# A change to a kernel

A Trainium2 kernel in raw Bass. Each change is traced through the code before it is run; then its result is given, and at the end why.

## The inputs

From the reference program:

~~~python
D_MODEL = 1024
BATCH = 1
SEQ = 256
DEPTH = 1
N_MIXERS = 4
NORM_EPS = 1e-6
NEG_INF = -1e30
F32 = jnp.float32
MOBA_HEADS = 16
MOBA_HEAD_DIM = D_MODEL // MOBA_HEADS
MOBA_BLOCK = 256
MOBA_TOPK = 3
MOBA_Q_CHUNK = 16
RWKV_HEAD_DIM = 64
RWKV_HEADS = D_MODEL // RWKV_HEAD_DIM
RWKV_DECAY_LORA = 64
RWKV_AAA_LORA = 64
RWKV_GATE_LORA = 160
RWKV_GN_EPS = 64e-5
RWKV_N_MIX = 6
SSD_D_INNER = 2 * D_MODEL
SSD_HEAD_DIM = 64
SSD_HEADS = SSD_D_INNER // SSD_HEAD_DIM
SSD_GROUPS = 4
SSD_STATE = 128
SSD_CONV = 4
SSD_CHUNK = 128
SSD_CONV_DIM = SSD_D_INNER + 2 * SSD_GROUPS * SSD_STATE
SSD_IN_DIM = SSD_D_INNER + SSD_CONV_DIM + SSD_HEADS
SSD_NORM_EPS = 1e-5
CONF_KERNEL = 31
CONF_LN_EPS = 1e-5
D_FF = 2816
FFN_CONV = 3
HEAD_DIM = 64
N_SB_HEADS = 8
N_FOX_HEADS = 8
SB_WIDTH = N_SB_HEADS * HEAD_DIM
FOX_WIDTH = N_FOX_HEADS * HEAD_DIM
MIX_WIDTH = SB_WIDTH + FOX_WIDTH
IN_WIDTH = 3 * SB_WIDTH + 3 * FOX_WIDTH + N_FOX_HEADS
BLOCK_Q = 128
N_MOD = 9
EPS = 1e-6
def setup_inputs(seed=0):
    out = dict(first_inputs(seed))
    for name, value in second_inputs(seed + 1).items():
        if name != "x":
            out[name + "_2"] = value
    return out
def setup_inputs(seed=0):
    import zlib
    import numpy as np
    out = dict(_drawn_inputs(seed))
    spreads = {}
    factors = {'norm_mix': 6.647,
     'norm_ffn': 3.605,
     'ffn_conv_b': 6.878,
     'b_mod_2': 3.667,
     'g_ffn1_2': 6.365,
     'g_mix_2': 4.587,
     'g_q_2': 8.0,
     'g_k_2': 8.0,
     'g_ffn2_2': 7.975}
    for name, (base, spread) in spreads.items():
        noise = np.random.default_rng([zlib.crc32(name.encode()), seed]).standard_normal(out[name].shape)
        drawn = base * np.exp(spread * noise) if base else spread * noise
        out[name] = jnp.asarray(drawn.astype(out[name].dtype))
    for name, factor in factors.items():
        out[name] = (out[name] * factor).astype(out[name].dtype)
    return out
~~~

## The kernel

This version passes the check below. Parts that the changes do not touch are left out, as marked.

~~~python
from contextlib import ExitStack
import numpy as np
import concourse.bass as bass
from concourse import mybir
ALU = mybir.AluOpType
ACT = mybir.ActivationFunctionType
F32 = mybir.dt.float32
F32R = mybir.dt.float32r
BF16 = mybir.dt.bfloat16
AX_X = mybir.AxisListType.X
P = 128
S = 256
D = 1024
KD = D // P
FF = 2816
KF = FF // P
C = 256
KS = 8
SA = S + 2
EPS = 1e-6
NEG = -1e30
RAW = 3
SPL = 3
MR = 3
class Queue:
    def __init__(self, sem, serial=False):
        self.sem = sem
        self.serial = serial
        self.count = 0
        self.items = []
    def put(self, fn, *waits, sig=True):
        flat = []
        for w in waits:
            if w is None:
                continue
            flat += list(w) if isinstance(w, list) else [w]
        if self.serial and self.count:
            flat.append((self.sem, self.count))
        if sig:
            self.count += 1
        self.items.append((flat, fn, self.sem if sig else None, 1))
        return (self.sem, self.count) if sig else None
    def dma(self, dst, src, slot, *waits):
        flat = []
        for w in waits:
            if w is None:
                continue
            flat += list(w) if isinstance(w, list) else [w]
        slot[1] += 16
        self.items.append((flat, lambda e: e.dma_start(dst, src), slot[0], 16))
        return (slot[0], slot[1])
    def play(self, eng):
        seen = {}
        for waits, fn, sem, inc in self.items:
            for s, v in waits:
# ... lines 56 to 59 left out
            if sem is not None:
                ins.then_inc(sem, inc)
def build_program(nc, a, out):
    ctx = ExitStack()
    with ctx:
        def sb(name, shape, dt=F32):
            return ctx.enter_context(nc.sbuf_tensor(name, shape, dt))
        def sem(name):
            return ctx.enter_context(nc.semaphore(name))
        banks = [ctx.enter_context(nc.psum_tensor(f"bank{i}", [P, 512], F32)) for i in range(8)]
        raw = sb("raw", [P, RAW, KS, C])
        whi = sb("whi", [P, SPL, KS, C], F32R)
        wlo = sb("wlo", [P, SPL, KS, C], F32R)
        XT = sb("XT", [P, KD, S])
# ... lines 74 to 80 stand in the diff
        mring = sb("mring", [P, MR, 1024])
        macc = sb("macc", [P, 2, 1024])
# ... lines 83 to 89 stand in the diff
        blk = sb("blk", [P, P])
        upn = sb("upn", [P, P])
        negf = sb("negf", [P, P])
        m384 = sb("m384", [P, 3, P])
        identb = sb("identb", [P, P], BF16)
        negb = sb("negb", [P, 2 * P], BF16)
        vec = sb("vec", [P, P])
        cvec = sb("cvec", [P, 4, 44])
        gqk = sb("gqk", [P, 8])
# ... lines 99 to 103 left out
        bcol = sb("bcol", [P, 4])
        epsc = sb("epsc", [P, 1])
        bfc = sb("bfc", [P, 1])
        rs = sb("rs", [P, 3, 4])
        with ExitStack() as scope:
            Hhi = scope.enter_context(nc.sbuf_tensor("Hhi", [P, KF, S], F32R))
            Hlo = scope.enter_context(nc.sbuf_tensor("Hlo", [P, KF, S], F32R))
# ... lines 111 to 118 stand in the diff
        V = Queue(sem("s_dve"))
        A = Queue(sem("s_act"))
        T = Queue(sem("s_pe"))
        G = Queue(sem("s_pool"), serial=True)
# ... lines 123 to 130 stand in the diff
        def slabs_of(tag, w, k_tiles, cols, width=C):
            found = []
            for c0 in cols:
                k0 = 0
                while k0 < k_tiles:
                    nk = min(KS, k_tiles - k0)
                    src = w[k0 * P:(k0 + nk) * P, c0:c0 + width].rearrange("(k p) c -> p k c", p=P)
                    found.append((tag, c0, k0, nk, k0 + nk == k_tiles, width, src))
                    k0 += nk
            return found
        def pairs(tags, ws, k_tiles, cols):
            found = []
            for c0 in cols:
# ... lines 144 to 162 stand in the diff
        slabs = [(ph,) + s for ph, ss in phases for s in ss]
        read = {b: [] for b in range(8)}
# ... lines 165 to 168 left out
        k_ident = select(identf[:, :], 0, 1, [[-1, P]], ALU.not_equal, 1.0, k)
# ... lines 170 to 181 left out
        select(upn[:, :], 0, 1, [[-1, P]], ALU.is_gt, 0.0, k)
        k = G.put(lambda e: e.memset(m384[:, :, :], 1.0))
# ... lines 184 to 192 stand in the diff
        r = 0
        VC = {}
# ... lines 195 to 202 left out
        for i in range(3):
            pieces.append((stg[0:44, P * (1 + i):P * (2 + i)], a["ffn_conv_w"][0, i].rearrange("(r c) -> r c", c=P)))
# ... lines 205 to 231 stand in the diff
        NMU = 72
        mod_loaded, mod_used, mod_tok = {}, {}, {}
        pend_mod = []
        def mod_load(u):
            if u >= NMU:
                return
            c, kt = divmod(u, 8)
            before = mod_used.get(u - MR)
            mod_loaded[u] = SP.dma(mring[:, u % MR, :], wm[kt * P:(kt + 1) * P, c * D:(c + 1) * D],
                                   mod_slot[u % MR], before)
        mod_state = {"u": 0, "red": {}}
        def mod_step():
# ... lines 244 to 253 left out
            else:
                mod_used[u] = V.put(lambda e: e.scalar_tensor_tensor(out=d, in0=w, scalar=s, in1=d, op0=ALU.mult,
# ... lines 256 to 267 stand in the diff
                    t = T.put(lambda e, o=o, w=w: e.matmul(o, w, onesf[:, 0:1], start=True, stop=True),
                              ready, k_ones, read[b], sig=(j == 7))
                mod_state["red"][c] = t
                o = modT[:, 8 * c:8 * c + 8]
                bm = VC["b_mod_2"] + 8 * c
                mod_tok[c] = V.put(lambda e: e.tensor_tensor(o, banks[b][:, 0:8], vec[:, bm:bm + 8], ALU.add), t)
# ... lines 274 to 296 stand in the diff
                self.ready = {}
                self.sum_tok = [None, None]
                self.last_read = None
        sq_read = {}
        xt_tok = {}
        acc_free = [None]
# ... lines 303 to 316 stand in the diff
                else:
                    sc = norm.extra[:, n:n + 1]
                    t3 = A.put(lambda e, s=s, sc=sc: e.activation(s, x, ACT.Square, scale=sc), x_ready,
# ... lines 320 to 329 left out
        def rstd(dst, src, scale, waits, free):
            l = lnb[:, 0, :]
            t = A.put(lambda e: e.activation(l, src, ACT.Ln, bias=epsc[:, 0:1], scale=scale), *waits)
# ... lines 333 to 353 left out
        def modulation(c_shift, c_scale, gname, nf=False):
# ... lines 355 to 363 left out
            t2 = A.put(lambda e: e.activation(Ahi[:, :, S:SA], shb[:, :, :], ACT.Copy), t1)
# ... lines 365 to 393 stand in the diff
            bk = banks[b]
# ... lines 395 to 397 left out
            else:
                parts = ((0, 0, P), (P, P, S))
                for o0, q0, nk in parts:
                    T.put(lambda e, o0=o0, q0=q0, nk=nk: e.matmul(bk[:, o0:o0 + nk], q[:, q0:q0 + P], kk[:, 0:nk],
                                                                  start=True, stop=False), *w, read[b], sig=False)
# ... lines 403 to 409 stand in the diff
                              k_const)
            st["bank"], st["t"] = b, t
        def softmax(h, st):
# ... lines 413 to 420 left out
            A.put(lambda e: e.activation(p[:, 0:P], bk[:, 0:P], ACT.Exp, bias=m[:, 0:1], accum_out=s[:, 0:1]), t,
                  w8_free.get(w8))
# ... lines 423 to 435 stand in the diff
                       sig=(j == 2))
            w8_free[st["n"] % 3] = t
            i = 3 + st["n"] % 2
            w = W8[:, i, :]
            t = A.put(lambda e: e.activation(w, bk[:, 0:3 * P], ACT.Copy), t, w8_free.get(i))
            read[b] = [t]
            st["w"], st["t"], st["slot"] = w, t, i
        def sticks(h, st):
# ... lines 444 to 455 stand in the diff
                                                        op1=ALU.subtract))
            read[b] = [t2]
# ... lines 458 to 464 stand in the diff
            T.put(lambda e: e.matmul(bk[:, P:S], upn[:, :], sp[:, P:S], start=True, stop=False), sig=False)
            T.put(lambda e: e.matmul(bk[:, P:S], negf[:, :], sp[:, S:S + P], start=False, stop=True), sig=False)
            t = T.put(lambda e: e.matmul(bk[:, S:S + P], upn[:, :], sp[:, S:S + P], start=True, stop=True))
            w = W8[:, 4 * (st["n"] % 2) + 3, :]
            t = V.put(lambda e: e.tensor_tensor(lb, lb, bk[:, 0:3 * P], ALU.add), t, st["t2"])
            read[b] = [t]
            t = A.put(lambda e: e.activation(w, lb, ACT.Exp), t, w8_free.get(("sb", st["n"] % 2)))
            msk = m384[:, :, :].rearrange("p a b -> p (a b)")
            t = V.put(lambda e: e.tensor_tensor(w, w, msk, ALU.mult), t)
# ... lines 474 to 480 stand in the diff
                  read[b] if h % 2 == 0 else None, v_done[ft_], sig=False)
# ... lines 482 to 487 stand in the diff
                t1 = A.put(lambda e: e.activation(hi, src, ACT.Copy), t)
                t2 = V.put(lambda e: e.tensor_tensor(lo, src, hi.bitcast(F32), ALU.subtract), t1)
                read[b] = [t2]
# ... lines 491 to 508 stand in the diff
        u_free, c_free, s_free, hb_free = {}, {}, {}, {}
        f_tok = None
        pending = []
        prev_phase = None
        tmp_free = {}
        x_free = {}
        hcol_tok = None
        next_norm = None
# ... lines 517 to 522 left out
        def post_qkv(c0, bk, cur, t):
# ... lines 524 to 532 left out
            for i in range(2):
# ... lines 534 to 536 left out
                if not mod:
                    t1 = V.put(lambda e, o=o, src=src: e.scalar_tensor_tensor(
# ... lines 539 to 558 left out
                    pending.append(("norm", tile, toks[i]))
            if base >= 16:
                pending.append(("turn", base, list(toks)))
# ... lines 562 to 569 stand in the diff
                            t2 = tr(banks[b][:, c:c + P], QKV[:, tile + i, h * P:(h + 1) * P], identf[:, :],
# ... lines 571 to 578 left out
                else:
# ... lines 580 to 586 stand in the diff
                    l = tmp[:, 2 + sl, :]
                    t3 = A.put(lambda e, b=b, l=l: e.activation(l, banks[b][:, 0:S], ACT.Ln, bias=epsc[:, 0:1],
# ... lines 589 to 597 left out
                    qk_tok[tile] = t5
# ... lines 599 to 606 stand in the diff
            t1 = V.put(lambda e: e.tensor_scalar(x, x, bfc[p, 0:1], None, ALU.add), t1, bf_tok)
            t2 = A.put(lambda e: e.activation(y, x, ACT.Abs), t1)
            t2 = A.put(lambda e: e.activation(y, y, ACT.Exp, scale=-1.0), t2)
            t2 = A.put(lambda e: e.activation(y, y, ACT.Ln, bias=1.0), t2)
# ... lines 611 to 686 stand in the diff
                b = bk[i]
                x = XT[:, n, :]
                if gate is None:
                    t1 = V.put(lambda e, x=x, b=b: e.tensor_tensor(x, banks[b][:, 0:S], x, ALU.add), t, x_free.get(n))
                else:
                    g = gate[:, n:n + 1]
                    t1 = V.put(lambda e, x=x, b=b, g=g: e.scalar_tensor_tensor(
# ... lines 694 to 700 left out
            if norm_next is None:
# ... lines 702 to 710 left out
                o = QKV[:, 2 * j:2 * j + 2, :]
# ... lines 712 to 725 stand in the diff
                    cs, sc = 8, 0.5
# ... lines 727 to 741 left out
                if ph in ("down2", "down4", "o3"):
                    ht = V.put(lambda e, cs=cs, sc=sc: e.tensor_scalar(hcol[:, :], modT[:, 8 * cs:8 * cs + 8], 1.0,
                                                                       sc, ALU.add, ALU.mult), mod_tok[cs])
# ... lines 745 to 758 stand in the diff
                    hi = whi[:, i % SPL, kt, j * P:j * P + m]
                    lo = wlo[:, i % SPL, kt, j * P:j * P + m]
                    o = banks[b][0:m, 0:ncol]
# ... lines 762 to 817 stand in the diff
        def play(queue, eng):
# ... lines 819 to 822 left out
            for waits, _, _, _ in tail:
                for s, v in waits:
# ... lines 825 to 858 left out
~~~

## The check

Each version is built for the chip and then run in the instruction-level simulator with its race detector on. The run must end, and the outputs must be finite and agree with the reference within bounds. A version can fail by a data race, a semaphore race, a deadlock, NaN or inf, wrong values, a read of memory that it has not written, or a refusal by the build. The simulator fills memory that was never written with NaN and refuses most reads of bytes that still belong to an earlier tile.

## Change 1, to the kernel above

~~~diff
--- before.py
+++ after.py
@@ -74,7 +74,6 @@
         Ahi = sb("Ahi", [P, KD, SA], F32R)
         Alo = sb("Alo", [P, KD, SA], F32R)
         with ExitStack() as scope:
-            ub = scope.enter_context(nc.sbuf_tensor("ub", [P, 4, SA], F32))
             ca = scope.enter_context(nc.sbuf_tensor("ca", [P, 4, S], F32))
             hb = scope.enter_context(nc.sbuf_tensor("hb", [P, 2, S], F32))
         QKV = sb("QKV", [P, 24, S])
@@ -83,7 +82,7 @@
         Rr = sb("Rr", [P, 3, S])
         lnb = sb("lnb", [P, 1, S])
         acc = sb("acc", [P, 2, S])
-        sq = sb("sq", [P, 4, S])
+        sq = sb("sq", [P, 3, S])
         tmp = sb("tmp", [P, 4, S])
         identf = sb("identf", [P, P])
         onesf = sb("onesf", [P, P])
@@ -111,8 +110,9 @@
         Ohi = sb("Ohi", [P, KD, S], F32R)
         Olo = sb("Olo", [P, KD, S], F32R)
         Vn = sb("Vn", [P, 2, D])
-        FA = sb("FA", [P, 4, S])
-        FB = sb("FB", [P, 4, S])
+        FA = sb("FA", [P, 4, S], F32R)
+        FB = sb("FB", [P, 4, S], F32R)
+        fr = sb("fr", [P, 4, S], F32R)
         W8 = sb("W8", [P, 8, 3 * P])
         xn = QKV[:, 0:8, :].rearrange("p (b a) c -> p b (a c)", b=2)
         stg = QKV[:, 8:12, :].rearrange("p a c -> p (a c)")
@@ -123,8 +123,9 @@
         SP = Queue(None)
         raw_slot = [[sem(f"s_raw{i}"), 0] for i in range(RAW)]
         mod_slot = [[sem(f"s_mod{i}"), 0] for i in range(MR)]
-        x_slot = [[sem(f"s_x{i}"), 0] for i in range(2)]
+        x_slot = [[sem(f"s_x{i}"), 0] for i in range(4)]
         stg_slot = [sem("s_stg"), 0]
+        stc_slot = [sem("s_stc"), 0]
         bf_slot = [sem("s_bf"), 0]
         f_slot = [sem("s_f"), 0]
         out_slot = [[sem(f"s_out{i}"), 0] for i in range(4)]
@@ -144,19 +145,27 @@
                 for tag, w in zip(tags, ws):
                     found += slabs_of(tag, w, k_tiles, [c0])
             return found
+        def o_slabs(w):
+            s = slabs_of("o", w, KD, range(0, D, C))
+            cut = []
+            for lo_k, hi_k in ((0, 6), (6, 8)):
+                for c0 in (0, C):
+                    src = w[lo_k * P:hi_k * P, c0:c0 + C].rearrange("(k p) c -> p k c", p=P)
+                    cut.append(("o", c0, lo_k, hi_k - lo_k, hi_k == KD, C, src))
+            return cut + s[2:]
         up, down = a["ffn_w_up"][0], a["ffn_w_down"][0]
         w_in = a["w_in_2"][0]
         allc = range(0, D, C)
         phases = [
-            ("qkv1", slabs_of("qkv", a["moba_w_qkv"][0], KD, list(range(2048, 3072, C)) + list(range(0, 2048, C)))),
-            ("o1", slabs_of("o", a["moba_w_o"][0], KD, allc)),
+            ("qkv1", slabs_of("qkv", a["moba_w_qkv"][0], KD, [c + h for c in range(0, D, C) for h in (0, D, 2 * D)])),
+            ("o1", o_slabs(a["moba_w_o"][0])),
             ("up1", pairs(("cg", "cu"), (up[:, 0:FF], up[:, FF:2 * FF]), KD, range(0, FF, C))),
             ("down1", slabs_of("down", down, KF, allc)),
             ("up2", pairs(("g", "u"), (a["w1_gate_2"][0], a["w1_up_2"][0]), KD, range(0, FF, C))),
             ("down2", slabs_of("down", a["w1_down_2"][0], KF, allc)),
             ("qkv3", slabs_of("f", w_in, KD, [2976], 104)
-             + slabs_of("qkv", w_in, KD, [1024, 1280, 2560, 2816, 0, 256, 512, 768, 1536, 1792, 2048, 2304])),
-            ("o3", slabs_of("o", a["w_o_2"][0], KD, allc)),
+             + slabs_of("qkv", w_in, KD, [1536, 2048, 2560, 0, 512, 1024, 1792, 2304, 2816, 256, 768, 1280])),
+            ("o3", o_slabs(a["w_o_2"][0])),
             ("up4", pairs(("g", "u"), (a["w2_gate_2"][0], a["w2_up_2"][0]), KD, range(0, FF, C))),
             ("down4", slabs_of("down", a["w2_down_2"][0], KF, allc)),
         ]
@@ -184,9 +193,10 @@
         k = select(m384[:, 0, :], 0, -1, [[1, P]], ALU.is_gt, 0.0, k)
         k_const = select(m384[:, 2, :], 0, -1, [[1, P]], ALU.is_gt, 0.0, k)
         xd = a["x"][0]
-        for b in range(2):
-            x_tok_b = SP.dma(xn[:, b, :], xd[b * P:(b + 1) * P, :], x_slot[b])
-        x_tok = [(s[0], s[1]) for s in x_slot]
+        x_tok = {}
+        for q in range(4):
+            x_tok[q] = SP.dma(xn[:, :, q * C:(q + 1) * C],
+                              xd[:, q * C:(q + 1) * C].rearrange("(b p) c -> p b c", p=P), x_slot[q])
         def rows(name, lo):
             return a[name].rearrange("a (r c) -> (a r) c", c=P)
         pieces = []
@@ -205,27 +215,45 @@
         pieces.append((stg[0:44, 4 * P:5 * P], a["ffn_conv_b"][0].rearrange("(r c) -> r c", c=P)))
         pieces.append((stg[0:4, 5 * P:6 * P], a["g_q_2"][0].rearrange("(r b) c -> r (b c)", b=2)))
         pieces.append((stg[0:4, 6 * P:7 * P], a["g_k_2"][0].rearrange("(r b) c -> r (b c)", b=2)))
-        for dst, src in pieces:
-            stg_tok = SP.dma(dst, src, stg_slot)
-        bf_tok = SP.dma(bfc[96:104, 0:1], a["b_f_2"].rearrange("a h -> h a"), bf_slot)
-        loaded, split_tok, done = {}, {}, {}
+        for i, (dst, src) in enumerate(pieces):
+            if i < 8:
+                stg_tok = A.dma(dst, src, stg_slot)
+            else:
+                stc_tok = A.dma(dst, src, stc_slot)
+        bf_tok = A.dma(bfc[96:104, 0:1], a["b_f_2"].rearrange("a h -> h a"), bf_slot)
+        loaded, split_tok, done, raw_used = {}, {}, {}, {}
         def load(i):
             if i >= len(slabs):
                 return
             _, _, _, _, nk, _, width, src = slabs[i]
-            before = split_tok[i - RAW] if i >= RAW else None
+            before = raw_used[i - RAW] if i >= RAW else None
             loaded[i] = SP.dma(raw[:, i % RAW, 0:nk, 0:width], src, raw_slot[i % RAW], before)
+        fill_list = []
         def split(i):
             if i >= len(slabs):
                 return
-            _, _, _, _, nk, _, width, _ = slabs[i]
-            w = raw[:, i % RAW, 0:nk, 0:width]
-            hi, lo = whi[:, i % SPL, 0:nk, 0:width], wlo[:, i % SPL, 0:nk, 0:width]
-            free = done[i - SPL] if i >= SPL else None
-            t1 = A.put(lambda e: e.activation(hi, w, ACT.Copy), loaded[i], free)
-            t2 = V.put(lambda e: e.tensor_tensor(lo, w, hi.bitcast(F32), ALU.subtract), loaded[i], free, t1)
-            split_tok[i] = [t1, t2]
-            load(i + RAW)
+            nk, width = slabs[i][4], slabs[i][6]
+            split_tok[i] = {}
+            step = 2
+            for k0 in range(0, nk, step):
+                fill_list.append((i, k0, min(nk, k0 + step), width, k0 + step >= nk))
+        def fill(n=1):
+            for _ in range(min(n, len(fill_list))):
+                i, k0, k1, width, final = fill_list.pop(0)
+                w = raw[:, i % RAW, k0:k1, 0:width]
+                hi, lo = whi[:, i % SPL, k0:k1, 0:width], wlo[:, i % SPL, k0:k1, 0:width]
+                free = done[i - SPL] if i >= SPL else None
+                t1 = A.put(lambda e, hi=hi, w=w: e.activation(hi, w, ACT.Copy), loaded[i], free)
+                t2 = V.put(lambda e, lo=lo, w=w, hi=hi: e.tensor_tensor(lo, w, hi.bitcast(F32), ALU.subtract),
+                           loaded[i], free, t1)
+                for k in range(k0, k1):
+                    split_tok[i][k] = [t1, t2]
+                if final:
+                    raw_used[i] = [t1, t2]
+                    load(i + RAW)
+        def put_split(i):
+            while fill_list and fill_list[0][0] <= i:
+                fill(1)
         for i in range(RAW):
             load(i)
         wm = a["w_mod_2"][0]
@@ -256,12 +284,13 @@
                                                                      op1=ALU.add), mod_loaded[u], mod_used[u - 1])
             mod_load(u + MR)
             if kt == 7:
-                pend_mod.append(c)
-        def mod_reduce():
-            while pend_mod:
-                c = pend_mod.pop(0)
+                pend_mod.append((c, now[0]))
+        now = [0]
+        def mod_reduce(force=False):
+            while pend_mod and (force or now[0] >= pend_mod[0][1] + 2):
+                c, _ = pend_mod.pop(0)
                 ready = mod_used[8 * c + 7]
-                b = 5
+                b = 6
                 for j in range(8):
                     w = macc[:, c % 2, j * P:(j + 1) * P]
                     o = banks[b][:, j:j + 1]
@@ -274,23 +303,14 @@
                 read[b] = [mod_tok[c]]
         def tr(o, i, idn, *w, sig=True):
             return T.put(lambda e: e.transpose(o, i, idn), *w, sig=sig)
-        tr(banks[6][:, 0:P], stg[:, 0:P], identf[:, :], stg_tok, k_ident, sig=False)
-        for i in range(2):
-            t = tr(banks[6][:, P + 4 * i:P + 4 * i + 4], stg[0:4, (5 + i) * P:(6 + i) * P], identf[0:4, 0:4])
+        t = tr(banks[6][:, 0:P], stg[:, 0:P], identf[:, :], stg_tok, k_ident)
         k_vec0 = V.put(lambda e: e.tensor_copy(vec[:, :], banks[6][:, 0:P]), t)
-        k_gqk0 = V.put(lambda e: e.tensor_copy(gqk[:, :], banks[6][:, P:P + 8]), t)
-        for i in range(4):
-            t = tr(banks[7][:, 44 * i:44 * i + 44], stg[0:44, (1 + i) * P:(2 + i) * P], identf[0:44, 0:44])
-        k_cvec = V.put(lambda e: e.tensor_copy(cvec[:, :, :].rearrange("p a b -> p (a b)"), banks[7][:, 0:176]), t)
-        k_gq = V.put(lambda e: e.tensor_scalar(gqk[:, 0:4], gqk[:, 0:4], 0.125, None, ALU.mult), k_gqk0)
+        read[6] = [k_vec0]
         cc = VC["c_2"]
         k_ccol = A.put(lambda e: e.activation(ccol[:, :], vec[:, cc:cc + 8], ACT.Silu), k_vec0)
-        read[6] = [k_vec0, k_gqk0]
-        read[7] = [k_cvec]
-        for u in range(MR):
-            mod_load(u)
         class Norm:
-            def __init__(self, cols, cols_tok, extra=None, extra_tok=None, modulated=False):
+            def __init__(self, cols, cols_tok, extra=None, extra_tok=None, modulated=False, late=False):
+                self.late = late
                 self.cols, self.cols_tok = cols, cols_tok
                 self.extra, self.extra_tok = extra, extra_tok
                 self.width = SA if modulated else S
@@ -303,14 +323,34 @@
         def take(norm, n, x_ready, a_free):
             g = norm.cols[:, n:n + 1]
             x = XT[:, n, :]
+            if norm.late:
+                add_squares(norm, n, x, x_ready, [])
+                return
             hi, lo = Ahi[:, n, 0:S], Alo[:, n, 0:S]
             t1 = A.put(lambda e: e.activation(hi, x, ACT.Copy, scale=g), x_ready, norm.cols_tok, a_free)
             t2 = V.put(lambda e: e.scalar_tensor_tensor(out=lo, in0=x, scalar=g, in1=hi.bitcast(F32), op0=ALU.mult,
                                                         op1=ALU.subtract), t1, x_ready, norm.cols_tok)
             norm.ready[n] = [t1, t2]
-            reads = [t2]
+            add_squares(norm, n, x, x_ready, [t2])
+        def take_late(norm):
+            r, rt = finish_norm(norm)[0:2]
+            for n in range(KD):
+                y = tmp[:, n % 4, :]
+                t0 = V.put(lambda e, n=n, y=y: e.scalar_tensor_tensor(
+                    out=y, in0=XT[:, n, :], scalar=norm.cols[:, n:n + 1], in1=r, op0=ALU.mult, op1=ALU.mult), rt,
+                    xt_tok[n], norm.ready[n - 4] if n >= 4 else None)
+                t1 = A.put(lambda e, n=n, y=y: e.activation(Ahi[:, n, 0:S], y, ACT.Copy), t0)
+                norm.ready[n] = [t0, t1]
+                for m in ([n - 1] if n else []) + ([n] if n == KD - 1 else []):
+                    t2 = V.put(lambda e, m=m: e.tensor_tensor(Alo[:, m, 0:S], tmp[:, m % 4, :],
+                                                              Ahi[:, m, 0:S].bitcast(F32), ALU.subtract),
+                               norm.ready[m])
+                    norm.ready[m] = [norm.ready[m][1], t2]
+            for n in range(KD):
+                x_free[n] = norm.ready[n]
+        def add_squares(norm, n, x, x_ready, reads):
             for j in range(2 if norm.extra is not None else 1):
-                slot = (2 * n + j) % 4
+                slot = (2 * n + j) % 3
                 s = sq[:, slot, :]
                 if j == 0:
                     t3 = A.put(lambda e, s=s: e.activation(s, x, ACT.Square), x_ready, sq_read.get(slot))
@@ -365,29 +405,44 @@
             t3 = V.put(lambda e: e.tensor_tensor(Alo[:, :, S:SA], shb[:, :, :], Ahi[:, :, S:SA].bitcast(F32),
                                                  ALU.subtract), t2)
             return t, [t2, t3]
-        split(0)
         f0 = VC["norm_mix"]
         norm = Norm(vec[:, f0:f0 + 8], k_vec0)
+        split(0)
         for n in range(KD):
-            b = (4, 5, 6, 7)[n % 4]
+            b = (4, 5, 7, 6)[n % 4]
             for h in range(2):
-                t = tr(banks[b][:, h * P:(h + 1) * P], xn[:, h, n * P:(n + 1) * P], identf[:, :], x_tok, read[b],
-                       k_ident, sig=(h == 1))
+                t = tr(banks[b][:, h * P:(h + 1) * P], xn[:, h, n * P:(n + 1) * P], identf[:, :], x_tok[n // 2],
+                       read[b], k_ident, sig=(h == 1))
             t = V.put(lambda e, n=n, b=b: e.tensor_copy(XT[:, n, :], banks[b][:, 0:S]), t)
             read[b] = [t]
             take(norm, n, t, None)
             xt_tok[n] = t
+            if n >= 4:
+                fill(1)
         for i in range(1, SPL):
             split(i)
+            put_split(i)
+        for i in range(4):
+            t = tr(banks[7][:, 44 * i:44 * i + 44], stg[0:44, (1 + i) * P:(2 + i) * P], identf[0:44, 0:44], stc_tok,
+                   read[7])
+        k_cvec = V.put(lambda e: e.tensor_copy(cvec[:, :, :].rearrange("p a b -> p (a b)"), banks[7][:, 0:176]), t)
+        read[7] = [k_cvec]
+        for i in range(2):
+            t = tr(banks[6][:, 4 * i:4 * i + 4], stg[0:4, (5 + i) * P:(6 + i) * P], identf[0:4, 0:4], read[6])
+        k_gqk0 = V.put(lambda e: e.tensor_copy(gqk[:, :], banks[6][:, 0:8]), t)
+        read[6] = [k_gqk0]
+        k_gq = V.put(lambda e: e.tensor_scalar(gqk[:, 0:4], gqk[:, 0:4], 0.125, None, ALU.mult), k_gqk0)
+        for u in range(MR):
+            mod_load(u)
         w8_free = {}
         v_done = {}
         qk_tok = {}
-        S_BANKS = (4, 0, 1)
-        T_BANKS = (5, 6)
-        O_BANKS = (2, 3)
+        S_BANKS = (4, 5)
+        T_BANKS = (6,)
+        O_BANKS = (7,)
         def scores(h, st):
             ft_, po = h // 2, 64 * (h % 2)
-            b = S_BANKS[st["n"] % 3]
+            b = S_BANKS[st["n"] % 2]
             q = QKV[po:po + 64, ft_, :]
             kk = QKV[po:po + 64, 8 + ft_, :]
             w = [qk_tok[ft_], qk_tok[8 + ft_]]
@@ -403,7 +458,7 @@
                     if st["kind"] == "fox":
                         i, r0 = (h - 8) // 2, 64 * (h % 2)
                         T.put(lambda e, o0=o0, q0=q0, nk=nk, i=i, r0=r0: e.matmul(
-                            bk[:, o0:o0 + nk], FA[r0:r0 + 2, i, q0:q0 + P], FB[r0:r0 + 2, i, 0:nk],
+                            bk[:, o0:o0 + nk], FA[r0:r0 + 4, i, q0:q0 + P], FB[r0:r0 + 4, i, 0:nk],
                             start=False, stop=False), st["f"], sig=False)
                     t = T.put(lambda e, o0=o0, nk=nk: e.matmul(bk[:, o0:o0 + nk], identb[:, :],
                                                                negb[:, 2 * P - nk:2 * P], start=False, stop=True),
@@ -423,13 +478,16 @@
             t = A.put(lambda e: e.activation(p[:, P:3 * P], bk[:, P:3 * P], ACT.Exp, bias=m[:, 1:2],
                                              accum_out=s[:, 1:2]))
             read[b] = [t]
+            st["p"], st["s"], st["t"], st["i"] = p, s, t, i
+        def softmax_scale(h, st):
+            p, s, t, i = st["p"], st["s"], st["t"], st["i"]
             t = V.put(lambda e: e.reciprocal(s, s), t)
             V.put(lambda e: e.tensor_scalar(p[:, 0:P], p[:, 0:P], s[:, 0:1], None, ALU.mult), t)
             t = V.put(lambda e: e.tensor_scalar(p[:, P:3 * P], p[:, P:3 * P], s[:, 1:2], None, ALU.mult))
             w8_free[("rs", i)] = t
-            st["p"], st["t"] = p, t
+            st["t"] = t
         def turn(h, st):
-            b = T_BANKS[st["n"] % 2]
+            b = T_BANKS[0]
             bk, p = banks[b], st["p"]
             for j in range(3):
                 t = tr(bk[:, j * P:(j + 1) * P], p[:, j * P:(j + 1) * P], identf[:, :], st["t"], read[b],
@@ -444,12 +502,16 @@
             b, t = st["bank"], st["t"]
             z = banks[b][:, 0:3 * P]
             j = st["n"] % 2
-            l, sp, lb = (W8[:, 3 * j + i, :] for i in range(3)) if False else (
-                W8[:, 4 * j, :], W8[:, 4 * j + 1, :], W8[:, 4 * j + 2, :])
-            msk = m384[:, :, :].rearrange("p a b -> p (a b)")
+            l = W8[:, 4 * j, :]
             t = A.put(lambda e: e.activation(l, z, ACT.Abs), t, w8_free.get(("sb", j)))
             t = A.put(lambda e: e.activation(l, l, ACT.Exp, scale=-1.0), t)
-            t = A.put(lambda e: e.activation(l, l, ACT.Ln, bias=1.0), t)
+            st["t"] = A.put(lambda e: e.activation(l, l, ACT.Ln, bias=1.0), t)
+        def sticks_sum(h, st):
+            b, t = st["bank"], st["t"]
+            z = banks[b][:, 0:3 * P]
+            j = st["n"] % 2
+            l, sp, lb = W8[:, 4 * j, :], W8[:, 4 * j + 1, :], W8[:, 4 * j + 2, :]
+            msk = m384[:, :, :].rearrange("p a b -> p (a b)")
             t1 = V.put(lambda e: e.scalar_tensor_tensor(out=sp, in0=z, scalar=0.0, in1=l, op0=ALU.max, op1=ALU.add),
                        t, w8_free.get(("sb", j)))
             t2 = V.put(lambda e: e.scalar_tensor_tensor(out=lb, in0=z, scalar=0.0, in1=l, op0=ALU.min,
@@ -458,7 +520,7 @@
             t3 = V.put(lambda e: e.tensor_tensor(sp, sp, msk, ALU.mult), t1, k_const)
             st["sp"], st["lb"], st["t3"], st["t2"], st["slot"] = sp, lb, t3, t2, ("sb", j)
         def later(h, st):
-            b = T_BANKS[st["n"] % 2]
+            b = T_BANKS[0]
             bk, sp, lb = banks[b], st["sp"], st["lb"]
             T.put(lambda e: e.matmul(bk[:, 0:P], upn[:, :], sp[:, 0:P], start=True, stop=True), st["t3"], read[b],
                   k_const, sig=False)
@@ -474,7 +536,7 @@
             st["w"], st["t"] = w, t
         def values(h, st):
             ft_, po = h // 2, 64 * (h % 2)
-            b = O_BANKS[ft_ % 2]
+            b = O_BANKS[0]
             o, w = banks[b][po:po + 64, :], st["w"]
             v0, v1 = Vn[:, 0, h * 64:h * 64 + 64], Vn[:, 1, h * 64:h * 64 + 64]
             T.put(lambda e: e.matmul(o[:, 0:P], v0, w[:, 0:P], start=True, stop=True), st["t"],
@@ -482,6 +544,7 @@
             T.put(lambda e: e.matmul(o[:, P:S], v0, w[:, P:S], start=True, stop=False), sig=False)
             t = T.put(lambda e: e.matmul(o[:, P:S], v1, w[:, S:S + P], start=False, stop=True))
             w8_free[st["slot"]] = t
+            t_last[0] = t
             if h % 2:
                 src = banks[b][:, 0:S]
                 hi, lo = Ohi[:, ft_, :], Olo[:, ft_, :]
@@ -491,18 +554,33 @@
                 o_tok[ft_] = [t1, t2]
         o_tok = {}
         def attention(heads, kind, f=None):
-            states = [{"n": i, "kind": kind, "f": f} for i in range(len(heads))]
-            mid, turned = (sticks, later) if kind == "sb" else (softmax, turn)
             n = len(heads)
-            skew = 1 if kind == "sb" else 2
-            for i in range(n + skew + 1):
-                if i < n:
-                    scores(heads[i], states[i])
-                    mid(heads[i], states[i])
-                if skew <= i < n + skew:
-                    turned(heads[i - skew], states[i - skew])
-                if skew + 1 <= i:
-                    values(heads[i - skew - 1], states[i - skew - 1])
+            st = [{"n": i, "kind": kind, "f": f} for i in range(n)]
+            for i in range(n + 3):
+                if kind == "sb":
+                    if i >= 2 and i - 2 < n:
+                        values(heads[i - 2], st[i - 2])
+                    if i < n:
+                        scores(heads[i], st[i])
+                        sticks(heads[i], st[i])
+                    if 1 <= i <= n:
+                        later(heads[i - 1], st[i - 1])
+                    if i < n:
+                        sticks_sum(heads[i], st[i])
+                    if i == n + 1:
+                        return
+                else:
+                    if i >= 3:
+                        values(heads[i - 3], st[i - 3])
+                    if 2 <= i < n + 2:
+                        turn(heads[i - 2], st[i - 2])
+                    if i < n:
+                        scores(heads[i], st[i])
+                    if 1 <= i <= n:
+                        softmax_scale(heads[i - 1], st[i - 1])
+                    if i < n:
+                        softmax(heads[i], st[i])
+                yield
         group = 0
         R, R_tok, x1_tok = None, None, None
         h_tok, s_tok = {}, {}
@@ -562,8 +640,11 @@
         def pend():
             while pending:
                 kind, tile, t = pending.pop(0)
+                if kind == "unlock":
+                    unlock(tile, t)
+                    continue
                 if kind == "turn":
-                    b = 6 + (tile // 2) % 2
+                    b = 4 + (tile // 2) % 2
                     for i in range(2):
                         for h in range(2):
                             c = h * S + i * P
@@ -580,7 +661,7 @@
                     q = QKV[:, tile, :]
                     sl = tile % 2
                     s = tmp[:, sl, :]
-                    b = 6 + tile % 2
+                    b = 6
                     t1 = A.put(lambda e, s=s, q=q: e.activation(s, q, ACT.Square), t, tmp_free.get(sl))
                     t2 = T.put(lambda e, b=b, s=s: e.matmul(banks[b][:, 0:S], blk[:, :], s, start=True, stop=True),
                                t1, read[b], k_const)
@@ -599,8 +680,8 @@
         def post_f(b, t):
             p = slice(96, 104)
             x, y = tmp[p, 0, :], tmp[p, 1, :]
-            k1 = G.put(lambda e: e.memset(FA[:, :, :], 1.0), t)
-            k1 = G.put(lambda e: e.memset(FB[:, :, :], 1.0))
+            k1 = G.put(lambda e: e.memset(FA[:, :, :].bitcast(F32), 1.0), t)
+            k1 = G.put(lambda e: e.memset(FB[:, :, :].bitcast(F32), 1.0))
             t1 = V.put(lambda e: e.tensor_tensor(x, banks[b][p, 0:S], R[p, :], ALU.mult), t, R_tok)
             t1 = V.put(lambda e: e.tensor_scalar(x, x, banks[b][p, S:S + 1], None, ALU.add), t1)
             read[b] = [t1]
@@ -611,76 +692,86 @@
             t3 = V.put(lambda e: e.scalar_tensor_tensor(out=x, in0=x, scalar=0.0, in1=y, op0=ALU.min,
                                                         op1=ALU.subtract), t2)
             t3 = V.put(lambda e: e.tensor_tensor_scan(tmp[p, 2, :], x, x, 0.0, ALU.add, ALU.bypass), t3)
-            t4 = V.put(lambda e: e.tensor_scalar(tmp[p, 3, :], tmp[p, 2, :], -1.0, None, ALU.mult), t3)
+            F = tmp[p, 2, :]
+            t4 = A.put(lambda e: e.activation(fr[p, 0, :], F, ACT.Copy), t3)
+            t5 = V.put(lambda e: e.tensor_tensor(fr[p, 1, :], F, fr[p, 0, :].bitcast(F32), ALU.subtract), t4)
+            for q in range(2):
+                t6 = V.put(lambda e, q=q: e.tensor_scalar(fr[p, 2 + q, :], fr[p, q, :].bitcast(F32), -1.0, None,
+                                                          ALU.mult), t5)
             for h in range(8):
                 i, r0 = h // 2, 64 * (h % 2)
-                SP.dma(FA[r0:r0 + 1, i, :], tmp[96 + h:97 + h, 2, :], f_slot, t4, k1)
-                tok = SP.dma(FB[r0 + 1:r0 + 2, i, :], tmp[96 + h:97 + h, 3, :], f_slot, t4, k1)
+                for q in range(2):
+                    G.dma(FA[r0 + q:r0 + q + 1, i, :], fr[96 + h:97 + h, q, :], f_slot, t6, k1)
+                    tok = G.dma(FB[r0 + 2 + q:r0 + 3 + q, i, :], fr[96 + h:97 + h, 2 + q, :], f_slot, t6, k1)
             tmp_free[0] = tmp_free[1] = t3
-            tmp_free[2] = tmp_free[3] = tok
+            tmp_free[2] = tmp_free[3] = t5
             return tok
         def post_conv(tag, j, bk, t):
             half = 0 if tag == "cg" else 22
             ts = []
             for i in range(2):
                 sl = (0 if tag == "cg" else 2) + i
-                u = ub[:, sl, :]
-                t1 = V.put(lambda e, u=u, b=bk[i]: e.tensor_tensor(u[:, 2:SA], banks[b][:, 0:S], R, ALU.mult),
-                           t, R_tok, u_free.get(sl), k_ub)
-                read[bk[i]] = [t1]
                 c = half + 2 * j + i
-                y = ca[:, sl, :]
-                t2 = A.put(lambda e, u=u, y=y, c=c: e.activation(y, u[:, 2:SA], ACT.Identity, bias=cvec[:, 3, c:c + 1],
-                                                                 scale=cvec[:, 2, c:c + 1]), t1, c_free.get(sl), k_cvec)
-                ts.append((t2, t1))
-            for tap in (1, 0):
+                u, y = banks[bk[i]], ca[:, sl, :]
+                ts.append(A.put(lambda e, u=u, y=y, c=c: e.activation(
+                    y, u[:, 0:S], ACT.Identity, bias=cvec[:, 3, c:c + 1], scale=cvec[:, 2, c:c + 1]), t,
+                    c_free.get(sl), k_cvec))
+            for back in (1, 2):
+                fill(1)
                 for i in range(2):
                     sl = (0 if tag == "cg" else 2) + i
                     c = half + 2 * j + i
-                    u, y = ub[:, sl, :], ca[:, sl, :]
-                    t3 = V.put(lambda e, u=u, y=y, c=c, tap=tap: e.scalar_tensor_tensor(
-                        out=y, in0=u[:, tap:tap + S], scalar=cvec[:, tap, c:c + 1], in1=y, op0=ALU.mult,
-                        op1=ALU.add), *ts[i])
-                    ts[i] = (t3, None)
-                    u_free[sl] = t3
+                    u, y = banks[bk[i]], ca[:, sl, :]
+                    ts[i] = V.put(lambda e, u=u, y=y, c=c, back=back: e.scalar_tensor_tensor(
+                        out=y[:, back:S], in0=u[:, 0:S - back], scalar=cvec[:, 2 - back, c:c + 1], in1=y[:, back:S],
+                        op0=ALU.mult, op1=ALU.add), ts[i])
+                    read[bk[i]] = [ts[i]]
+            ts = [(x, None) for x in ts]
+            fill(1)
+            if tag == "cg":
+                for i in range(2):
+                    y = ca[:, i, :]
+                    s_tok[i] = A.put(lambda e, y=y: e.activation(y, y, ACT.Silu), ts[i][0])
+            else:
+                put_hidden(j, [lambda e, o, i=i: e.tensor_tensor(o, ca[:, 2 + i, :], ca[:, i, :], ALU.mult)
+                               for i in range(2)], [[ts[i][0], s_tok[i]] for i in range(2)])
+        hb_tok = {}
+        def put_hidden(j, fns, waits):
             for i in range(2):
-                sl = (0 if tag == "cg" else 2) + i
-                y = ca[:, sl, :]
-                if tag == "cg":
-                    t4 = A.put(lambda e, y=y: e.activation(y, y, ACT.Silu), ts[i][0])
-                    s_tok[i] = t4
-                else:
-                    put_hidden(2 * j + i, i, lambda e, o, y=y, i=i: e.tensor_tensor(o, y, ca[:, i, :], ALU.mult),
-                               ts[i][0], s_tok[i])
-                    c_free[sl] = c_free[i] = hb_tok[i]
-        hb_tok = {}
-        def put_hidden(n, i, fn, *waits):
-            o = hb[:, i, :]
-            t = V.put(lambda e: fn(e, o), *waits, hb_free.get(i))
-            hb_tok[i] = t
-            hi, lo = Hhi[:, n, :], Hlo[:, n, :]
-            t1 = A.put(lambda e: e.activation(hi, o, ACT.Copy), t)
-            t2 = V.put(lambda e: e.tensor_tensor(lo, o, hi.bitcast(F32), ALU.subtract), t1)
-            hb_free[i] = t2
-            h_tok[n] = [t1, t2]
+                o = hb[:, i, :]
+                t = V.put(lambda e, o=o, fn=fns[i]: fn(e, o), waits[i], hb_free.get(i))
+                hb_tok[i] = t
+                c_free[i] = c_free[2 + i] = t
+                hi = Hhi[:, 2 * j + i, :]
+                h_tok[2 * j + i] = [A.put(lambda e, hi=hi, o=o: e.activation(hi, o, ACT.Copy), t)]
+            fill(1)
+            for i in range(2):
+                n = 2 * j + i
+                hi, lo, o = Hhi[:, n, :], Hlo[:, n, :], hb[:, i, :]
+                t2 = V.put(lambda e, lo=lo, hi=hi, o=o: e.tensor_tensor(lo, o, hi.bitcast(F32), ALU.subtract),
+                           h_tok[n])
+                hb_free[i] = t2
+                h_tok[n].append(t2)
         def post_glu(tag, j, bk, t):
+            ts = []
             for i in range(2):
                 b = bk[i]
-                sl = i if tag == "g" else 2 + i
-                x = ca[:, sl, :]
-                t1 = V.put(lambda e, b=b, x=x: e.tensor_tensor(x, banks[b][:, 0:S], R, ALU.mult), t, R_tok,
-                           c_free.get(sl))
-                if tag == "g":
-                    bc = bcol[:, i:i + 1]
+                x = ca[:, i if tag == "g" else 2 + i, :]
+                ts.append(V.put(lambda e, b=b, x=x: e.tensor_tensor(x, banks[b][:, 0:S], R, ALU.mult), t, R_tok,
+                                c_free.get(i if tag == "g" else 2 + i)))
+            if tag == "g":
+                for i in range(2):
+                    b, bc, x = bk[i], bcol[:, i:i + 1], ca[:, i, :]
                     t2 = V.put(lambda e, b=b, bc=bc: e.tensor_copy(bc, banks[b][:, S:S + 1]), s_tok.get(i))
                     read[b] = [t2]
                     s_tok[i] = A.put(lambda e, x=x, bc=bc: e.activation(x, x, ACT.Silu, bias=bc), t2)
-                else:
-                    put_hidden(2 * j + i, i, lambda e, o, x=x, b=b, i=i: e.scalar_tensor_tensor(
-                        out=o, in0=x, scalar=banks[b][:, S:S + 1], in1=ca[:, i, :], op0=ALU.add, op1=ALU.mult),
-                        t1, s_tok[i])
-                    read[b] = [hb_tok[i]]
-                    c_free[sl] = c_free[i] = hb_tok[i]
+            else:
+                fill(1)
+                put_hidden(j, [lambda e, o, i=i, b=bk[i]: e.scalar_tensor_tensor(
+                    out=o, in0=ca[:, 2 + i, :], scalar=banks[b][:, S:S + 1], in1=ca[:, i, :], op0=ALU.add,
+                    op1=ALU.mult) for i in range(2)], [[ts[i], s_tok[i]] for i in range(2)])
+                for i in range(2):
+                    read[bk[i]] = [hb_tok[i]]
         def post_residual(c0, bk, t, gate, gate_tok, norm_next, ph):
             for i in range(2):
                 n = c0 // P + i
@@ -712,14 +803,53 @@
                 t3 = A.put(lambda e, o=o, src=src: e.activation(o, src, ACT.Copy), t2)
                 read[b] = [t3]
                 SP.dma(out[0].rearrange("(h p) c -> p h c", p=P)[:, :, c0:c0 + C], o, out_slot[j], t3)
-        r_reads = []
+        deferred, steps, f_done = [], [], []
+        gate = (None, None)
+        MOD_STEPS = {
+            "qkv1": lambda i: 1, "o1": lambda i: 1, "up1": lambda i: 0, "down1": lambda i: 2 - i % 2,
+            "up2": lambda i: int(i % 3 == 0), "down2": lambda i: 2 - i % 2, "qkv3": lambda i: 1, "o3": lambda i: 1,
+            "up4": lambda i: 1, "down4": lambda i: 0}
+        def heads_of(ph, c0):
+            if ph == "qkv1" and 2048 <= c0:
+                j = (c0 - 2048) // C
+                return "moba", list(range(4 * j, 4 * j + 4))
+            if ph == "qkv3" and 1024 <= c0 < 1536:
+                j = (c0 - 1024) // C
+                return "sb", list(range(4 * j, 4 * j + 4))
+            if ph == "qkv3" and 2560 <= c0:
+                j = (c0 - 2560) // C
+                return "fox", list(range(8 + 4 * j, 12 + 4 * j))
+            return None, []
+        def unlock(ph, c0):
+            kind, heads = heads_of(ph, c0)
+            if heads:
+                steps.append((kind, heads))
+        current = []
+        def attend(kt):
+            while steps:
+                if not current:
+                    kind, heads = steps[0]
+                    if kind != last_kind[0]:
+                        everything = [(V.sem, V.count), (A.sem, A.count)]
+                        w8_free.clear()
+                        for q in list(range(8)) + [("sb", 0), ("sb", 1)]:
+                            w8_free[q] = everything + [t_last[0]] if t_last[0] else everything
+                        last_kind[0] = kind
+                    current.append(attention(heads, kind, f_done[0] if f_done else None))
+                try:
+                    next(current[0])
+                    return
+                except StopIteration:
+                    current.pop()
+                    steps.pop(0)
+        last_kind, t_last = [None], [None]
         for i, (ph, tag, c0, k0, nk, last, width, _) in enumerate(slabs):
             first = ph != prev_phase
             prev_phase = ph
             if first and tag in ("o", "down"):
                 if ph == "o1":
                     g0 = VC["norm_ffn"]
-                    next_norm = Norm(vec[:, g0:g0 + 8], k_vec0)
+                    next_norm = Norm(vec[:, g0:g0 + 8], k_vec0, late=True)
                     gate = (None, None)
                 elif ph == "down4":
                     next_norm = None
@@ -745,14 +875,28 @@
                     gate = (hcol, ht)
             hiT, loT, toks, ncol = inputs_of(tag, ph)
             bk = (0, 1) if group % 2 == 0 else (2, 3)
+            if tag == "o":
+                bk = (0, 1) if c0 // C % 2 == 0 else (2, 3)
+            if tag == "o" and k0 == 6 and c0 == 0:
+                while steps:
+                    attend(0)
             nt = 1 if tag == "f" else 2
             shift = norm.shift if (first and ncol == SA) else None
+            put_split(i)
+            now[0] = i
             for kt in range(nk):
                 kg = k0 + kt
-                if first and ncol == (norm.width) and tag not in ("o", "down") and kt == 6:
+                if deferred and kt == 2:
                     got = finish_norm(norm)
                     R, R_tok = got[0], got[1]
-                    x1 = got[2] if len(got) > 2 else None
+                    if len(got) > 2:
+                        f0 = VC["norm_final"]
+                        for n in range(KD):
+                            x_free[n] = V.put(lambda e, n=n: e.scalar_tensor_tensor(
+                                out=XT[:, n, :], in0=XT[:, n, :], scalar=vec[:, f0 + n:f0 + n + 1], in1=Rr[:, 1, :],
+                                op0=ALU.mult, op1=ALU.mult), x_free[n], xt_tok[n], got[2])
+                            xt_tok[n] = x_free[n]
+                    deferred.pop()()
                 for j in range(nt):
                     m = 104 if tag == "f" else P
                     b = bk[j]
@@ -762,56 +906,49 @@
                     ah, al = hiT[:, kg, 0:ncol], loT[:, kg, 0:ncol]
                     fin = last and kt == nk - 1
                     T.put(lambda e, o=o, w=hi, x=ah, s=(kg == 0): e.matmul(o, w, x, start=s, stop=False),
-                          split_tok[i], toks[kg], read[b] if kg == 0 else None, shift, sig=False)
+                          split_tok[i][kt], toks[kg], read[b] if kg == 0 else None, shift, sig=False)
                     T.put(lambda e, o=o, w=hi, x=al: e.matmul(o, w, x, start=False, stop=False), sig=False)
                     t = T.put(lambda e, o=o, w=lo, x=ah, s=fin: e.matmul(o, w, x, start=False, stop=s),
                               sig=(kt == nk - 1 and j == nt - 1))
+                if kt % 2 == 1:
+                    if steps:
+                        attend(kt)
+                    fill(1)
+                if kt == 5:
+                    for _ in range(MOD_STEPS[ph](i)):
+                        mod_step()
             done[i] = t
+            pend()
             mod_reduce()
-            if tag in ("qkv", "f", "cg", "g") or (tag == "o"):
-                pass
-            pend()
-            if first and tag in ("g", "cg", "qkv", "f") and ph == "up2":
-                f0 = VC["norm_final"]
-                for n in range(KD):
-                    x_free[n] = V.put(lambda e, n=n: e.scalar_tensor_tensor(
-                        out=XT[:, n, :], in0=XT[:, n, :], scalar=vec[:, f0 + n:f0 + n + 1], in1=Rr[:, 1, :],
-                        op0=ALU.mult, op1=ALU.mult), x_free[n], xt_tok[n], x1)
-                    xt_tok[n] = x_free[n]
-            if ph == "up1" and first:
-                k_ub = V.put(lambda e: e.memset(ub[:, :, 0:2], 0.0), t)
-            if last:
-                group += 1
+            split(i + SPL)
+            def post(tag=tag, c0=c0, bk=bk, ph=ph, t=t, gate=gate, next_norm=next_norm):
                 if tag == "qkv":
                     post_qkv(c0, bk, ph, t)
                 elif tag == "f":
-                    f_tok = post_f(bk[0], t)
+                    f_done.append(post_f(bk[0], t))
                 elif tag in ("cg", "cu"):
                     post_conv(tag, c0 // C, bk, t)
                 elif tag in ("g", "u"):
                     post_glu(tag, c0 // C, bk, t)
                 else:
                     post_residual(c0, bk, t, gate[0], gate[1], next_norm, ph)
-            split(i + SPL)
-            if ph != "up1":
-                mod_step()
+            if last:
+                group += 1
+                if first and tag not in ("o", "down", "cg"):
+                    deferred.append(post)
+                else:
+                    post()
+            if tag == "qkv":
+                pending.append(("unlock", ph, c0))
             nxt = slabs[i + 1][0] if i + 1 < len(slabs) else None
             if nxt != ph:
                 r_free[0] = (V.sem, V.count)
-                if ph == "qkv1":
+                if ph in ("qkv1", "qkv3"):
                     pend()
-                    attention(list(range(16)), "moba")
-                elif ph == "qkv3":
-                    pend()
-                    attention(list(range(8)), "sb")
-                    w8_free.clear()
-                    w8_free_all = [(V.sem, V.count), (A.sem, A.count), (T.sem, T.count)]
-                    for q in range(8):
-                        w8_free[q] = w8_free_all
-                    attention(list(range(8, 16)), "fox", f_tok)
-                    w8_free.clear()
                 elif ph in ("o1", "down1", "down2", "o3"):
                     norm = next_norm
+                    if norm.late:
+                        take_late(norm)
         for q in out_slot:
             SP.items.append(([(q[0], q[1])], None, None, 0))
         block = ctx.enter_context(nc.Block())
~~~

### Trace

1. Hunks, in order.
- `ub` goes (4128 B, in the scope that `QKV` overlays). `sq` shrinks from 4 to 3 slots.
- `FA`, `FB` become F32R. `fr` (4096 B) is added after `FB`, in the region overlaying `Hhi`/`Hlo`.
- `x_slot` has 4 semaphores. `stc_slot` is new.
- `o_slabs` cuts the first two output columns into k 0..5 and k 6..7. Slab orders change in `qkv1` and `qkv3`.
- x arrives in quarters. Constants go through `A.dma`.
- `split` becomes `fill_list`, `fill`, `put_split`, in steps of 2 k-tiles.
- `mod_reduce` moves from bank 5 to bank 6 and is delayed.
- `Norm` gets `late`, with `take_late` and `add_squares`.
- Attention uses banks 4,5 (scores), 6 (turn), 7 (values), and becomes a generator.
- `pend` handles "unlock". `post_f` sends hi and lo parts. `post_conv` reads PSUM directly.
- The main loop runs `attend` at odd kt and defers some posts.

2. Space. Large tensors: raw, whi, wlo 73728; XT 8192; Ahi, Alo 16512; QKV 24576; mring 12288; macc 8192; Rr 3072; lnb 1024; acc 2048; sq 3072; tmp 4096. That is 156800. identf through gqk adds 6112, giving 162912. The last printed small ones (bcol, epsc, bfc, rs) add 72. The overlay was 45056 for `Hhi`+`Hlo`; the second set is now 24576+8192+4096+12288 = 49152. Sum 212136 plus the omitted lines 99 to 103. The Trainium skill's SBUF page gives about 208 KiB usable. About 700 B remain for unseen small columns (`modT` of 288 B among them), so a fit is likely but not proved.

3. Constants. `if i < 8:` sends eight pieces on `stg_slot`, and the vec transpose waits for `stg_tok` = 128. Are the first eight exactly the vec rows? The builder of those rows is left out. b_mod (72 rows) plus seven vectors of 8 rows makes 128, which is eight pieces and matches. The conv and g_q/g_k pieces use `stc_tok`, waited by the bank 7 transposes. Both waits are for the full total, so no partial count is trusted. x quarters: tile n waits `x_tok[n // 2]`, and columns 128n lie in quarter n//2. Closed.

4. Raw ring. `load(i + RAW)` runs when `final`, and waits `raw_used[i]`, the last A and V tokens of slab i. Both engines issue the earlier pieces first and are strict FIFO, so the tokens cover them. A piece waits `done[i - SPL]`, read when `fill` runs. `split(i + SPL)` is called after `done[i] = t`, so the key exists. Matmuls wait `split_tok[i][kt]`, filled by `put_split(i)`. Closed.

5. `post_f`. FA rows r0, r0+1 receive hi and lo of F and rows r0+2, r0+3 stay 1.0; FB is the mirror with -hi, -lo. The K=4 product is F_q - F_k. The DMAs wait t6 and k1. t6 follows t5, which waited t4. A float32r destination is a cast, which the Trainium skill's DMA page ties to GpSimd, and `G.dma` is that queue. All 32 DMAs share `f_slot`, but only the final total 512 is waited. Closed.

6. `post_conv`. `y[:, back:S] += w[2 - back] * u[:, 0:S - back]` equals the padded form: back 1 takes tap 1, back 2 takes tap 0. R is already in Ahi through `take_late`. The last V token goes into `read[bk[i]]`; the earlier A read is ordered by the V op's wait on it. One PSUM input per V instruction. `take_late` reuses `tmp[n % 4]` after `norm.ready[n - 4]`, which holds the A copy and the V subtract. Closed.

7. PSUM sharing. Scores and their readers (`softmax`, `sticks`, `sticks_sum`) fall in one generator step, so `read[4]` or `read[5]` is set before another user is queued. `turn`, `later`, the norm entry in `pend` and `mod_reduce` share bank 6, each waiting `read[6]`. The bank of `finish_norm` is in omitted lines. The two open `o` groups use (0,1) and (2,3), so neither start flag clears the other's bits.

8. Does every `o` slab find its attention output written? First `qkv1`: V slabs have index 2, 5, 8, 11. "unlock" is appended after the slab and popped by `pend` at the end of the next one. Group 0 unlocks at the end of slab 3, and slabs 4,5 give 8 `attend` calls for 7 steps. Groups 1 and 2 run in slabs 7,8 and 10,11. Group 3 (heads 12..15, tiles 6,7) unlocks at the phase's end. o1 slab 0 reads kg 0..5, from heads 0..11, all queued. Slab 2 (`k0 == 6 and c0 == 0`) drains `steps` before reading tiles 6,7. o1 is sound.

9. Same question for `qkv3`. The order is f, then `[1536, 2048, 2560, 0, 512, 1024, 1792, 2304, 2816, 256, 768, 1280]`. V slabs: 2560 at 3, fox heads 8..11; 1024 at 6, sb heads 0..3; 2816 at 9, fox heads 12..15; 1280 at 12, sb heads 4..7. The first three run in slabs 5-6, 8-9, 11-12. The last unlocks only in the `pend()` at the phase's end. Heads 4..7 have `ft_ = h // 2` = 2 and 3, not 6 and 7.

10. o3 slab 0 covers k0=0, nk=6, so kg 0..5, and includes 2 and 3. The drain needs `k0 == 6`, so it does not fire here. `attend` calls come at kt=1 (i=0), kt=3 (i=1), kt=5 (i=2). `values` for head 5, which creates `Ohi[:, 2, :]`, is at i=3; for head 7 (tile 3), at i=5. The matmuls of kt=2 and kt=3 are therefore queued on the PE ahead of those `values`.

11. What do those matmuls wait on and read? If `toks` is the `o_tok` dictionary, entries 2 and 3 still hold moba tokens from o1, long satisfied; nothing clears it. The lines of `inputs_of` are omitted, but the operand tile is `hiT[:, kg, ...]`, and `values` writes `Ohi[:, ft_, :]`. Those bytes were last written as `Hhi` tiles 2 and 3 in `up2`, finite numbers. So slab 0 multiplies rows 256..511 of `w_o_2` by up2 hidden values.

12. o3 slab 1 (c0=256): call 4 at kt=1 queues i=3, so tile 2 is new at kt=2. kt=3 reads tile 3 before call 5, and i=5 is call 6 at kt=5. Tile 3 is stale again. Nothing later redoes either product.

13. Is it a race? The A copy into `Ohi` waits on the `values` matmul, which the PE issues after the stale read; MATMULs complete in program order by the Trainium skill's TensorE page. The write is ordered after the read. No wait is left unmet either, so no hang.

14. Weighing: the SBUF fit is close but probable. The certain fault is o3: `o_slabs` assumes the last heads are tiles 6 and 7, while `qkv3` finishes with tiles 2 and 3. Output columns 0..511 of that residual take finite wrong terms. The forecast is wrong values; a never-written read is less likely, since the bytes hold finite `Hhi` data.

Verdict before the run: it gives wrong values (chance of passing: 4 in 100).

### Result

The version read memory that it had not written, or went out of bounds.

~~~text
RuntimeError: Attempt to read data for sbuf tensor Ohi (id: 44) accessed memory that's potentially conflicting with
  - Hhi (line 108, 
~~~

## Trying a fix

Step 10 found this fault: a read of `Ohi` (id: 44) meets bytes still owned by `Hhi`, declared at line 108; the message is cut after that. A repair must finish `qkv3` on tiles 6 and 7. Reordering its slabs does so and leaves `o_slabs` alone; o1 already fits.

~~~diff
--- before.py
+++ after.py
@@ -165,5 +165,5 @@
             ("down2", slabs_of("down", a["w1_down_2"][0], KF, allc)),
             ("qkv3", slabs_of("f", w_in, KD, [2976], 104)
-             + slabs_of("qkv", w_in, KD, [1536, 2048, 2560, 0, 512, 1024, 1792, 2304, 2816, 256, 768, 1280])),
+             + slabs_of("qkv", w_in, KD, [0, 512, 1024, 1536, 2048, 2560, 256, 768, 1280, 1792, 2304, 2816])),
             ("o3", o_slabs(a["w_o_2"][0])),
             ("up4", pairs(("g", "u"), (a["w2_gate_2"][0], a["w2_up_2"][0]), KD, range(0, FF, C))),
~~~

V slabs at 3, 6, 9 and 12 now unlock sb 0..3, fox 8..11, sb 4..7 and fox 12..15. An sb group needs 6 `attend` calls, a fox group 7, and each of the first three has 8, so tiles 0..5 are queued before o3 and the drain covers 6 and 7. Space and slab counts stay. The risk is a second fault later in o3, up4 or down4, or in left-out lines tied to the order. Chance of passing: 82 in 100.

The patched version passed the check.

The pass confirms that the new slab order removes the refused read and that no second fault followed in the check; the patched version was not run on a chip. The patch cures the fault with no added wait, and gives up only the change's fox-first order. Ending `qkv3` on tiles 6 and 7 was one repair and not the only one, as the try has it: draining `steps` before o3 slab 0, or cutting o3 so that tiles 2 and 3 come after the drain, would also queue every write before its read. `o_slabs` and the drain at `k0 == 6` still depend on tiles 6 and 7 being last. Nothing printed clears `o_tok` between phases, so its o1 entries could hide another such mismatch. The lines of `inputs_of` are left out, so that the o3 matmuls waited on those old entries is inferred; the read of `Ohi` itself is in the message.

## Why change 1 failed

The rule comes from the stated check: most reads are refused while the bytes still belong to an earlier tile. A consumer that starts on part of its input must start on the part whose producers are already queued. Before the change, `attention` ran whole at the end of each qkv phase, so every `Ohi` tile was queued before the first `o` matmul.

A chip would be harmed by the failing version. Matmuls complete in program order by the Trainium skill's TensorE page, so slab 0 multiplies rows 256..511 of `w_o_2`, and slab 1 rows 384..511, by old hidden values.

The trace in hindsight. Steps 9 to 12 reached the cause, and the pass of the patched version, which changes nothing but the order of the slabs, bears them out.

The false step is 14. It set the outcome to wrong values because "the bytes hold finite `Hhi` data", treating a read of unwritten memory as the only way to be refused. The check as printed also refuses most reads of bytes that still belong to an earlier tile. Step 11 had already stated that those bytes "were last written as `Hhi` tiles 2 and 3", and step 1 had placed that region as an overlay. The refusal comes at the read itself, before any output is compared.

Step 13 rightly ruled out a race and a hang. The tight space total of step 2 did no harm: the build accepted it.

To carry over. When a change reorders producers and lets a consumer start on part of them, check for each phase that the writes of the tiles which the consumer reads first are queued before those reads, and that the tiles of the last producer are read only after it is queued. A token table reused between phases can hide a missing producer, because its old entries are already satisfied. If the stale bytes belong to an overlaid tensor, this checker refuses most reads of them before values are compared.
